# A change to a kernel

A Trainium2 kernel in Tile. Each change is traced through the code before it is run; then its result is given, and at the end why.

## The inputs

From the reference program:

~~~python
D_MODEL = 1024
BATCH = 1
SEQ = 256
DEPTH = 2
D_MIX = D_MODEL
NSA_HEADS = 8
NSA_KV_GROUPS = 2
NSA_HEAD_DIM = 64
NSA_REP = NSA_HEADS // NSA_KV_GROUPS
CMP_BLOCK = 32
CMP_STRIDE = 16
CMP_HIDDEN = 128
SEL_BLOCK = 64
SEL_TOPN = 16
WINDOW = 512
Q_BLOCK = 128
HG_HEADS = 4
HG_DK = 128
HG_DV = 128
HG_CHUNK = 64
D_FF = 2816
ROPE_THETA = 10000.0
EPS = 1e-6
NEG = -1e30
NSA_Q_COLS = NSA_HEADS * NSA_HEAD_DIM
NSA_KV_COLS = NSA_KV_GROUPS * NSA_HEAD_DIM
NSA_GATE_COLS = 3 * NSA_HEADS
HG_K_COLS = HG_HEADS * HG_DK
HG_V_COLS = HG_HEADS * HG_DV
N_IN = NSA_Q_COLS + 6 * NSA_KV_COLS + NSA_GATE_COLS + 2 * HG_K_COLS + 2 * HG_V_COLS
kernel_name = "nsa_hgrn2_macaron_hybrid"
_first_inputs = setup_inputs
_narrow_inputs = setup_inputs
~~~

The reference program's inputs, by name, type and shape:

~~~text
x: float32 [1, 256, 1024]
ffn1_norm: float32 [2, 1024]
ffn1_w_gate: float32 [2, 1024, 2816]
ffn1_w_up: float32 [2, 1024, 2816]
ffn1_w_down: float32 [2, 2816, 1024]
mix_norm: float32 [2, 1024]
w_in: float32 [2, 1024, 3352]
q_norm: float32 [2, 64]
k_norm: float32 [2, 3, 64]
cmp_pos: float32 [2, 2, 32, 64]
cmp_w1: float32 [2, 2, 32, 64, 128]
cmp_w2: float32 [2, 2, 128, 64]
hgrn_lb_logits: float32 [2, 512]
hgrn_out_norm: float32 [2, 128]
w_out: float32 [2, 1024, 1024]
ffn2_norm: float32 [2, 1024]
ffn2_w_gate: float32 [2, 1024, 2816]
ffn2_w_up: float32 [2, 1024, 2816]
ffn2_w_down: float32 [2, 2816, 1024]
~~~

## The kernel

This version passes the check below. Parts that the changes do not touch are left out, as marked.

~~~python
import math
from contextlib import ExitStack
import numpy as np
import concourse.bass as bass
import concourse.tile as tile
from concourse import mybir
from concourse.masks import make_identity
F32 = mybir.dt.float32
F32R = mybir.dt.float32r
U8 = mybir.dt.uint8
AF = mybir.ActivationFunctionType
OP = mybir.AluOpType
AX = mybir.AxisListType
L, S, D, F = 2, 256, 1024, 2816
H, G, R, DH = 8, 2, 4, 64
HH, DK = 4, 128
# ... lines 17 to 44 left out
ORDER = ('q', 'kv', 'kw', 'hf', 'hq', 'hi', 'hg')
# ... lines 46 to 84 left out
class Op:
    def __init__(self, *alts, after=None):
        self.alts, self.after = alts, after
class Task:
    def __init__(self, gen, pen, deps, phase):
        self.gen, self.pen, self.deps, self.phase = gen, pen, list(deps), phase
        self.req = None
# ... lines 92 to 97 left out
class Sched:
    def __init__(self, nc):
        self.nc = nc
        self.free = {"PE": 1.0, "ACT": 1.9, "DVE": 1.0, "POOL": 0.9, "DMA": 0.56}
        self.moved = 0.0
        self.keys, self.slots, self.tasks = {}, {}, []
        self.table = None
        self.cold = 0.0
        self.live = {}
    def spawn(self, gen, pen=0.0, deps=(), phase=None):
# ... lines 108 to 111 left out
        self.tasks.append(t)
# ... lines 113 to 120 left out
    def resolve(self, t):
# ... lines 122 to 137 left out
        elif what == "acq":
            have = self.slots[arg]
# ... lines 140 to 143 left out
            got = [have.pop(0) for _ in range(n)]
# ... lines 145 to 147 left out
        elif what == "rel":
            for x in t.req[2]:
                self.slots[arg].append((x, list(t.deps)))
# ... lines 151 to 156 left out
    def run(self):
        while self.tasks:
# ... lines 159 to 161 left out
            for t in self.tasks:
                if not isinstance(t.req, Op):
                    continue
# ... lines 165 to 200 left out
def size(ap):
    n = 1
    for x in ap.shape[1:]:
        n *= x
    return n
def wait(x):
    return ("wait", x)
def put(x):
    return ("set", x)
def acq(x, n=1):
    return ("acq", x, n)
def rel(x, *objs):
    return ("rel", x, objs)
class Block:
# ... lines 215 to 222 stand in the diff
        super().__init__(tc.nc)
        self.tc, self.io, self.out = tc, io, out
        self.per = ctx.enter_context(tc.tile_pool(name="per", bufs=1))
        psum = ctx.enter_context(tc.tile_pool(name="psum", bufs=1, space=bass.MemoryType.PSUM))
        ctx.enter_context(tc.manual_schedule())
        bank = lambda n: psum.tile([128, 512], F32, name=n)
        for h in range(2):
            self.slots[f"acc{h}"] = [(bank(f"acc{h}{i}"), []) for i in range(2)]
        self.slots["short"] = [(bank(f"short{i}"), []) for i in range(3)]
        self.slots["po"] = [(bank("po"), [])]
        big = lambda n, dt: self.per.tile([128, 2, 512], dt, name=n)
        self.slots["raw"] = [(big(f"raw{i}", F32), []) for i in range(RAW)]
        self.slots["ring"] = [((big(f"hi{i}", F32R), big(f"lo{i}", F32R)), []) for i in range(RING)]
        self.units, self.phases = [], []
        self.raw, self.split_w = {}, {}
        self.used = {}
        self.at = [0, 0]
        self.phase_at = [0, 0]
        self.gain = {}
    def P(self, cost, fn, after=None):
        return Op(("PE", cost, fn, None), after=after)
# ... lines 244 to 248 left out
        return Op(self._act(out, in_, func, k), after=after)
    def copy(self, out, in_, after=None):
        ps = in_psum(in_)
        c = 0.065 + (0.00104 if ps else 0.00052) * size(in_)
        return Op(self._act(out, in_, AF.Copy, {}), ("DVE", c, lambda: self.nc.vector.tensor_copy(out, in_), None), after=after)
    def tt(self, out, a, b, op, pool=False, after=None):
        n = size(out)
        alts = [("DVE", 0.065 + 0.00104 * n, lambda: self.nc.vector.tensor_tensor(out, a, b, op), None)]
        if pool:
            alts.append(("POOL", 0.13 + 0.00213 * n, lambda: self.nc.gpsimd.tensor_tensor(out, a, b, op), None))
        return Op(*alts, after=after)
    def ts(self, out, a, s1, s2=None, op0=OP.mult, op1=None, pool=False, act=False, after=None):
# ... lines 261 to 265 left out
        if pool:
            alts.append(("POOL", 0.1 + (0.0039 if aps else 0.00095) * n, lambda: self.nc.gpsimd.tensor_scalar(out, a, s1, s2, **k), None))
        if act:
            alts.append(self._act(out, a, AF.Copy, dict(scale=s1)))
        return Op(*alts, after=after)
    def V(self, n, fn, after=None, rate=0.00104):
        return Op(("DVE", 0.065 + rate * n, fn, None), after=after)
    def G(self, cost, fn, after=None):
        return Op(("POOL", cost, fn, None), after=after)
    def dma(self, out, in_, nbytes):
        return Op(("DMA", nbytes / 360e3, lambda: self.nc.sync.dma_start(out, in_), None))
    def rsqrt(self, dst, src):
        n = src.shape[1]
        return self.G(0.3 + 0.165 * n, lambda: self.nc.gpsimd.tensor_tensor(dst, src, self.half[:, :n], OP.pow))
    def transposes(self, pairs):
        def fn():
            for o, i in pairs:
                self.nc.tensor.transpose(o, i, self.ident[:i.shape[0], :i.shape[0]])
        return self.P(0.109 * len(pairs), fn)
    def split(self, hi, lo, src):
        yield self.A(hi, src)
        yield self.tt(lo, src, hi.bitcast(F32), OP.subtract)
    def rope_norm(self, st, n):
        yield self.ts(st[:, 1], st[:, 0], 1.0 / n[1], EPS, op0=OP.mult, op1=OP.add)
        yield self.rsqrt(st[:, 0], st[:, 1])
    def load_stream(self):
        for i, u in enumerate(self.units):
            (t,) = yield acq("raw")
            v = t if u.block.wide is None else four(t)
            self.raw[i] = t
            if i < BOOT:
                for k in range(2):
                    for ap, off in u.srcs:
                        n = ap.shape[1]
                        yield self.dma(t[:, k, off:off + n], ap[128 * k:128 * k + 128], 512 * n)
                    yield put(("raw", i, k))
                yield put(("raw", i))
                continue
            for ap, off in u.srcs:
                k, n = ap.shape
                yield self.dma(v[:, :, off:off + n], ap.rearrange("(t p) n -> p t n", p=128), 4 * k * n)
            yield put(("raw", i))
    def hi_stream(self):
        for i, u in enumerate(self.units):
# ... lines 310 to 315 stand in the diff
            if i < BOOT:
                base = self.last_acq
                for t in range(2):
                    yield ("deps", base)
                    yield wait(("raw", i, t))
                    yield self.copy(s[0][:, t], self.raw[i][:, t])
                    yield put(("hi", i, t))
            else:
                yield self.A(s[0][:, :, :n], self.raw[i][:, :, :n])
            yield put(("hi", i))
    def lo_stream(self):
        for i, u in enumerate(self.units):
            self.at_lo = i
            yield ("deps", [])
            if i < BOOT:
                for t in range(2):
                    yield wait(("hi", i, t))
                    hi, lo = self.split_w[i]
                    r = self.raw[i]
                    yield self.tt(lo[:, t], r[:, t], hi[:, t].bitcast(F32), OP.subtract)
                    yield put(("lo", i, t))
                yield put(("lo", i))
# ... lines 338 to 343 stand in the diff
            yield self.tt(lo[:, :, :n], r[:, :, :n], hi[:, :, :n].bitcast(F32), OP.subtract, pool=POOL_LO)
            yield put(("lo", i))
            yield rel("raw", r)
    def prep_pen(self, which):
        lead = getattr(self, which) - max(self.at)
        return PREP[min(max(lead, 0), 3)]
    def stream(self, h):
        for p, (a, b) in enumerate(self.phases):
            self.phase_at[h] = p
            for i in range(a, b):
                u = self.units[i]
                self.at[h] = i
                if u.block.wide is not None:
                    if h:
                        yield wait(("wide", i))
                    else:
                        yield from self.wide_unit(i, u, p)
                    continue
                if i >= BOOT:
                    yield wait(("lo", i))
                if u.need:
                    yield wait(u.need(h))
                k = u.block
                if u.first:
                    (k.ps[h],) = yield acq(f"acc{h}")
                if i < BOOT:
                    yield wait(("lo", i, 0))
                ps, (hi, lo) = k.ps[h], self.split_w[i]
                def mm(t):
# ... lines 373 to 388 stand in the diff
            self.phase_at[h] = p + 1
    def wide_unit(self, i, u, p):
        yield wait(("lo", i))
        for h in range(2):
            yield wait(u.need(h))
        k = u.block
        if u.first:
            (k.ps[0],) = yield acq(f"acc{k.wide}")
        ps = k.ps[0].rearrange("p (c t) -> p c t", c=2)
        hi, lo = (four(x) for x in self.split_w[i])
        f = self.nc.tensor.matmul
        def mm(c, t):
            j = slice(128 * c, 128 * c + 128)
            xh, xl = self.XH[:, u.kt + t], self.XL[:, u.kt + t]
            f(ps[:, c], hi[:, t, j], xh, start=u.first and c == t == 0, stop=False)
            f(ps[:, c], hi[:, t, j], xl, start=False, stop=False)
            f(ps[:, c], lo[:, t, j], xh, start=False, stop=u.last and c == 1 and t == 3)
        def two(c, t):
            mm(c, t)
            mm(c, t + 1)
        for c in range(2):
            for t in (0, 2):
                yield self.P(6 * (0.0025 + 256 / 2400), lambda: two(c, t))
        yield rel("ring", self.split_w.pop(i))
        yield put(("wide", i))
        if u.last:
# ... lines 415 to 424 left out
    def add_phase(self, us, opened):
        a = len(self.units)
        self.units += us
        self.phases.append((a, len(self.units)))
        self.opened.append(opened)
# ... lines 430 to 434 left out
                yield put(("open", p))
                yield wait(lambda: min(self.phase_at) > p and self.live.get(p, 0) == 0)
    def start(self):
        nc, per = self.nc, self.per
        self.X, self.XN, self.ss, self.rs = [], [], [], []
        self.XH, self.XL = (per.tile([128, 8, 256], F32R, name=n) for n in ("xh", "xl"))
        for h in range(2):
            self.X.append(per.tile([128, D], F32, name=f"x{h}"))
            self.XN.append(per.tile([128, D], F32, name=f"xn{h}"))
            self.ss.append(per.tile([128, 2], F32, name=f"ss{h}"))
            self.rs.append(per.tile([128, 2], F32, name=f"rs{h}"))
        self.ident = per.tile([128, 128], F32, name="ident")
        self.identr = per.tile([128, 128], F32R, name="identr")
        self.con = per.tile([128, C_END], F32, name="con")
# ... lines 449 to 455 stand in the diff
        t = lambda shape, name: per.tile(shape, F32, name=name)
        self.lvmask = per.tile([128, len(LEVELS), 64], U8, name="lvmask")
        self.LB, self.OML = t([128, L, HH], "LB"), t([128, L, HH], "OML")
        self.lg, self.lt, self.mx = t([L * HH, 128], "lg"), t([128, L, HH], "lt"), t([128, HH], "lmx")
        self.gq, self.og, self.cg, self.sg = t([128, 4, 64], "gq"), t([128, DK], "og"), t([128, 2, 4, 64], "cg"), t([128, 2, 4, 64], "sgn")
# ... lines 461 to 473 stand in the diff
        def x(h, a, b):
            c = slice(256 * a, 256 * b)
            yield self.dma(self.X[h][:, c], io["x"][0, 128 * h:128 * h + 128, c], (b - a) << 17)
            for i in range(a, b):
                yield put(("x", h, i))
        yield from x(0, 0, 1)
        yield self.dma(self.grow, io["ffn1_norm"][0].rearrange("(k p) -> k p", p=128), 1 << 12)
        yield put("grow")
        self.spawn(self.load_stream())
        for i, h, a, b in BOOT_X:
            yield wait(lambda: ("raw", i) in self.keys or ("raw", 0, i + 1) in self.keys)
            yield from x(h, a, b)
        yield wait(lambda: ("raw", 6) in self.keys)
        yield from self.load_gain(0)
        yield wait(lambda: ("raw", 10) in self.keys)
        yield self.dma(self.con, con, 4 * 128 * C_END)
        yield put("con")
    def boot_pool(self):
        yield self.G(0.6, lambda: make_identity(self.nc, self.ident))
        yield put("ident")
    def first_gain(self):
        yield wait("grow")
        yield wait("ident")
        (pt,) = yield acq("short")
        yield self.transposes([(pt[:, :8], self.grow)])
        yield self.copy(self.gcol, pt[:, :8])
        yield put("gcol")
        yield rel("short", pt)
    def first_turn(self, h, n):
# ... lines 503 to 505 left out
        (pt,) = yield acq("short")
        yield self.transposes([(pt[:, 128 * k:128 * k + 128], self.X[h][:, 256 * n + 128 * k:256 * n + 128 * k + 128]) for k in range(2)])
        yield wait("gcol")
        for k in range(2):
            kt, src = 2 * n + k, pt[:, 128 * k:128 * k + 128]
            g = self.gcol[:, kt:kt + 1]
            hi, lo = (y[:, kt, 128 * h:128 * h + 128] for y in self.XG)
            yield self.A(hi, src, scale=g)
            yield self.V(128, lambda: self.nc.vector.scalar_tensor_tensor(lo, src, g, hi.bitcast(F32), op0=OP.mult, op1=OP.subtract), rate=0.0012)
        yield rel("short", pt)
        yield put(("xg", h, n))
    def first_norm(self, h):
# ... lines 518 to 521 left out
        yield from self.norm(h, 0)
# ... lines 523 to 526 left out
        yield self.dma(g, bass.AP(tensor=ap.tensor, offset=ap.offset + l * D, ap=[[0, 128], [1, D]]), 1 << 19)
        yield put(("gain", i))
    def next_gain(self, i):
        yield wait(("xn", i, 0))
        yield wait(("xn", i, 1))
        if i + 1 < len(self.norms):
            yield from self.load_gain(i + 1)
    def square(self, h, n):
        c = slice(512 * n, 512 * n + 512)
        return self.A(self.XN[h][:, c], self.X[h][:, c], AF.Square, scale=D ** -0.5, accum_out=self.ss[h][:, n:n + 1])
    def resid(self, h, n, ps, k, p):
        c = slice(512 * n, 512 * n + 512)
# ... lines 539 to 543 left out
    def norm(self, h, i):
# ... lines 545 to 550 left out
        for n in range(2):
            c = slice(512 * n, 512 * n + 512)
            toks.append((yield self.V(576, lambda: nc.vector.scalar_tensor_tensor(
# ... lines 554 to 558 left out
    def norm_turn(self, h, i, n):
        (pt,) = yield acq("short")
        yield self.transposes([(pt[:, 128 * k:128 * k + 128], self.XN[h][:, 512 * n + 128 * k:512 * n + 128 * k + 128])
                               for k in range(4)])
        s, c = slice(4 * n, 4 * n + 4), slice(128 * h, 128 * h + 128)
        yield from self.split(self.XH[:, s, c], self.XL[:, s, c], pt.rearrange("p (k t) -> p k t", k=4))
        yield put(("xT", i, h, n))
        yield rel("short", pt)
    def gact(self, h, kt):
        return [x[:, kt, 128 * h:128 * h + 128] for x in self.XG]
    def xact(self, h, kt):
        c = slice(128 * h, 128 * h + 128)
        return self.XH[:, kt, c], self.XL[:, kt, c]
    def ffn(self, l, pre):
        io = self.io
        p = len(self.phases)
        first, final = p == 0, p == 3 * L - 1
        wg, wu, wd = (io[f"{pre}_w_{x}"][l] for x in ("gate", "up", "down"))
        st = {}
        us = []
        def both_done(h, ps):
# ... lines 580 to 582 left out
            if first:
# ... lines 584 to 594 left out
            o = slice(128 * h, 128 * h + 128)
            yield from self.split(st["th"][:, :2, o], st["tl"][:, :2, o], pt[:, :256].rearrange("p (k t) -> p k t", k=2))
            yield put(("h", p, h, 0))
            yield rel("short", pt)
        def wide_gate_done(b):
            def done(ps):
# ... lines 601 to 604 left out
                st["wg", b] = sg
                yield put(("wg", p, b))
            return done
        def wide_up_done(b):
            def done(ps):
                yield wait(("wg", p, b))
                sg = st["wg", b]
                yield self.tt(sg, ps, sg, OP.mult)
                yield rel("acc1", ps)
                s = slice(2 + 2 * b, 4 + 2 * b)
                yield from self.split(st["th"][:, s], st["tl"][:, s], sg.rearrange("p (c t) -> p c t", c=2))
# ... lines 616 to 621 left out
        for k in range(4):
            us.append(Unit(b, 2 * k, [(w[256 * k:256 * k + 256, 0:256], o) for w, o in ((wg, 0), (wu, 256))], k == 0, k == 3,
                           self.gact if first else self.xact, (lambda h, k=k: ("xg", h, k)) if first else xneed(k)))
        for c in range(10):
            for a, (w, d) in enumerate(((wg, wide_gate_done), (wu, wide_up_done))):
                b = Block(512, d(c), wide=a)
                for k in range(2):
                    us.append(Unit(b, 4 * k, [(w[512 * k:512 * k + 512, 256 + 256 * c:512 + 256 * c], 0)], k == 0, k == 1,
                                   None, xneed(2 * k)))
        def down_done(n):
            def done(h, ps):
                if not final:
                    yield from self.resid(h, n, ps, 0.5, p)
                    if n:
                        yield wait(("ss", h, 0, p))
                        yield from self.norm(h, p + 1)
                else:
                    for a, b in ((0, 384), (384, 512)):
                        c = slice(512 * n + a, 512 * n + b)
# ... lines 641 to 645 left out
        act = lambda h, kt: (st["th"][:, kt, 128 * h:128 * h + 128], st["tl"][:, kt, 128 * h:128 * h + 128])
        for n in range(2):
            b = Block(512, down_done(n))
            for k in range(11):
                us.append(Unit(b, 2 * k, [(wd[256 * k:256 * k + 256, 512 * n:512 * n + 512], 0)], k == 0, k == 10, act,
                               lambda h, k=k: ("h", p, h, k)))
        def opened(pool, p):
            self.slots["sg"] = [(pool.tile([128, 512], F32, name=f"sg{i}"), []) for i in range(4)]
            st["th"], st["tl"] = (pool.tile([128, 22, 256], F32R, name=n) for n in ("th", "tl"))
            if first:
# ... lines 656 to 658 left out
        self.add_phase(us, opened)
    def mix_prepare(self, l):
        nc, per, con, io = self.nc, self.per, self.con, self.io
        if l == 0:
            yield wait("con")
            yield self.copy(self.identr, self.ident)
# ... lines 665 to 695 left out
        for h in range(2):
            yield self.G(0.6, lambda: nc.gpsimd.tensor_tensor(cg[:, h], gq, cos[:, h:h + 1].to_broadcast([128, 4, 64]), OP.mult))
            for a in range(2):
                o, i = slice(32 * a, 32 * a + 32), slice(32 - 32 * a, 64 - 32 * a)
                yield self.G(0.4, lambda: nc.gpsimd.tensor_tensor(
                    sg[:, h, :, o], gq[:, :, i], sin[:, h:h + 1, o].to_broadcast([128, 4, 32]), OP.mult))
        (pt,) = yield acq("short")
# ... lines 703 to 706 left out
    def mix(self, l):
        io, nc = self.io, self.nc
        p = len(self.phases)
        w, wo = io["w_in"][l], io["w_out"][l]
        M = {}
        us = []
        A, tt, ts, V, G, P = self.A, self.tt, self.ts, self.V, self.G, self.P
        key = lambda *x: (p,) + x
        sub = lambda gen, **k: self.spawn(gen, phase=p, **k)
        h4 = lambda x: x.rearrange("p (k t) -> p k t", k=HH)
        swap = [(slice(0, 32), slice(32, 64)), (slice(32, 64), slice(0, 32))]
        def blk(c0, n, done):
            b = Block(n, done)
            for k in range(4):
                us.append(Unit(b, 2 * k, [(w[256 * k:256 * k + 256, c0:c0 + n], 0)], k == 0, k == 3, self.xact,
                               lambda h, k=k: ("xT", p, h, k // 2)))
        def wide_blk(c0, done):
            for c in range(2):
                b = Block(512, lambda ps, c=c: done(c, ps), wide=c)
                for k in range(2):
                    us.append(Unit(b, 4 * k, [(w[512 * k:512 * k + 512, c0 + 256 * c:c0 + 256 * c + 256], 0)], k == 0, k == 1,
                                   None, lambda h, k=k: ("xT", p, h, k)))
        def q_task(h, ps):
# ... lines 730 to 732 left out
            (pair,) = yield acq("pth")
            sq, xr, t2 = [x.rearrange("p (n d) -> p n d", d=64) for x in bufs]
            qd = [x.rearrange("p (n a d) -> p n a d", n=4, a=2) for x in pair]
            src = ps.rearrange("p (n d) -> p n d", d=64)
            st = M["qst", h]
            yield A(sq, src, AF.Square)
            yield V(512, lambda: nc.vector.tensor_reduce(st[:, 0], sq, AX.X, OP.add))
            yield from self.rope_norm(st, (H, DH))
            x_ = yield tt(xr, src, st[:, 0, :, None].to_broadcast([128, H, 64]), OP.mult)
            yield rel(f"acc{h}", ps)
            cg = self.cg[:, h, 0:1].to_broadcast([128, H, 64])
            a_ = [(yield tt(sq, xr, cg, OP.mult, pool=True))]
            for o, i in swap:
                a_.append((yield tt(t2[:, :, o], xr[:, :, i], self.sg[:, h, 0:1, o].to_broadcast([128, H, 32]), OP.mult,
                                    pool=True, after=[x_])))
            for b, d in enumerate(qd):
                c = slice(4 * b, 4 * b + 4)
                hi = d[:, :, 0]
                yield tt(sq[:, c], sq[:, c], t2[:, c], OP.add, pool=True, after=a_)
                yield self.copy(hi, sq[:, c])
                yield tt(d[:, :, 1], sq[:, c], hi.bitcast(F32), OP.subtract, pool=True)
                yield put(key("qd", h, b))
                sub(q_turn(h, b, pair, d), deps=self.keys[key("qd", h, b)])
            yield rel("buf", *bufs)
        def q_turn(h, b, pair, d):
            (pt,) = yield acq("short")
            def fn():
                for k in range(4):
                    nc.tensor.transpose(pt[:, 128 * k:128 * k + 128].bitcast(F32R), d[:, k].rearrange("p a d -> p (a d)"),
                                        self.identr)
            yield P(0.24, fn)
            yield put(key("qt", h, b))
            if key("qt", h, 1 - b) in self.keys:
                yield wait(key("qt", h, 1 - b))
                yield rel("pth", pair)
            yield self.copy(M["qs", h][:, 4 * b:4 * b + 4], h4(pt))
# ... lines 769 to 776 stand in the diff
            M["kbufs", h] = [kr, ka]
            kr = kr[:, :384].rearrange("p (a g d) -> p a g d", a=3, g=2)
            ka = ka.rearrange("p (n a d) -> p n a d", n=4, a=2)
            M["kr", h], M["ka", h] = kr, ka
            yield wait("padded")
            p4 = ps.rearrange("p (a g d) -> p a g d", a=4, g=2)
            yield A(kr[:, 0:2], p4[:, 0::2])
            for a in range(2):
                yield A(ka[:, 2:4, a], p4[:, 1])
            yield put(key("kv", h))
            yield from values(h, 0, p4[:, 3])
            yield rel(f"acc{h}", ps)
            yield put(key("v", h, 0))
        def kw_task(h, ps):
# ... lines 791 to 800 left out
            yield from values(h, 1, p3[:, 1])
            yield rel(f"acc{h}", ps)
            yield put(key("v", h, 1))
        def gates_task(h):
            gt = M["gt", h]
            yield from small_sigmoid(gt.rearrange("p a b -> p (a b)"), gt.rearrange("p a b -> p (a b)"), 1.0)
# ... lines 807 to 809 left out
        def k_task(h):
# ... lines 811 to 816 left out
            st = M["kst", h]
            yield A(n6(sq), n6(kr), AF.Square)
            yield V(384, lambda: nc.vector.tensor_reduce(st[:, 0], n6(sq), AX.X, OP.add))
            yield from self.rope_norm(st, (6, DH))
            x_ = yield tt(n6(kr), n6(kr), st[:, 0, :, None].to_broadcast([128, 6, 64]), OP.mult)
            a_ = []
            for g in range(2):
                x, y, z = kr[:, :, g], t2[:, :, g], sq[:, :, g]
                for o, i in swap:
                    a_.append((yield tt(y[:, :, o], x[:, :, i], self.sg[:, h, 1:4, o], OP.mult, pool=True, after=[x_])))
                a_.append((yield tt(z, x, self.cg[:, h, 1:4], OP.mult, pool=True, after=[x_])))
            ends = []
            for y, c in ((kb, slice(2, 6)), (ka[:, 0:2], slice(0, 2))):
                yield tt(y[:, :, 0], n6(sq)[:, c], n6(t2)[:, c], OP.add, pool=True, after=a_)
                ends.append((yield self.copy(y[:, :, 1], y[:, :, 0])))
            sub(k_turn(h, bufs, kb), deps=[ends[0]])
            sub(c_turn(h), deps=[ends[1]])
            M["kbufs", h].append(None)
        def k_turn(h, bufs, kb):
# ... lines 836 to 839 left out
            for b, o in ((0, K_SEL[h]), (1, K_WIN[h])):
                yield from self.split(kh[:, :, o:o + 128], kl[:, :, o:o + 128], p4[:, b])
# ... lines 842 to 845 left out
        def c_turn(h):
# ... lines 847 to 850 left out
            a_ = yield self.copy(ce[0:64, :, 64 * h:64 * h + 64], p4[0:64, :, :, 0], after=[t_])
            b_ = yield self.copy(ce[64:128, :, 64 * h:64 * h + 64], p4[64:128, :, :, 1], after=[t_])
# ... lines 853 to 866 left out
        def compress_task():
# ... lines 868 to 873 left out
            for kind in range(2):
                for part in range(2):
# ... lines 876 to 878 left out
                    for g in range(2):
                        ends.append((yield tt(y[:, g, :16 - part], x[:, g, part:],
                                              pz[:, None, :].to_broadcast([128, 16 - part, 8]), OP.add, pool=True)))
                    if part:
                        ends.append((yield G(0.1, lambda: nc.gpsimd.memset(y[:, :, 15], 0.0))))
# ... lines 884 to 886 left out
            for j in range(8):
# ... lines 888 to 893 left out
                yield P(0.29, fn)
            yield rel("buf", *cab, *M["w1b"])
            hs, a, b, gv = M["hs"], M["gla"], M["glb"], M["gv"]
            yield self.copy(hs, pa[:, :128])
            yield rel("short", pa)
            (pt,) = yield acq("short")
            yield P(0.214, lambda: nc.tensor.matmul(pt[:, :64], hs, self.con[:, C_SEL:C_SEL + 64], start=True, stop=True))
# ... lines 901 to 905 left out
            yield from small_sigmoid(b, b, 2.0 * math.sqrt(2.0 / math.pi))
            yield tt(a, a, b, OP.mult)
            for g in range(2):
                yield V(64, lambda: nc.vector.tensor_copy(gv[:, g, :, 0:16], a[:, None, 32 + 16 * g:48 + 16 * g].to_broadcast([128, 4, 16])))
            (pt,) = yield acq("short")
            def fn():
                nc.tensor.matmul(pt[:, :32], self.w2[:, 0:2].rearrange("p a d -> p (a d)"), a[:, 0:32], start=True, stop=True)
                for g in range(2):
                    nc.tensor.matmul(pt[:, 64 + 64 * g:128 + 64 * g], gv[:, g].rearrange("p a b -> p (a b)"), self.w2[:, 2],
                                     start=True, stop=True)
            yield P(0.65, fn)
            kh, vcb = M["kh"], M["vcb"]
            yield from self.split(kh[:, :, K_CMP:K_CMP + 16], kh[:, :, K_CMP + 16:K_ALL], pt[:, :32].rearrange("p (g n) -> p g n", g=2))
            yield put(key("cmp"))
            p3 = pt[:, 64:192].rearrange("p (g d) -> p g d", g=2)
            for s in range(4):
                r = slice(32 * s, 32 * s + 32)
                o = 64 * (s % 2)
                yield self.copy(vcb[r, :, s // 2, o:o + 64], p3[r])
            yield put(key("vcb"))
            yield rel("short", pt)
        def small_sigmoid(dst, src, k):
            yield ts(dst, src, -k, LARGE, op0=OP.mult, op1=OP.min)
# ... lines 929 to 931 left out
        def attend_task(h, g):
# ... lines 933 to 939 left out
                b2 = [x.rearrange("p (a n) -> p a n", a=2) for x in bufs]
                pr = [b2[r // 2][:, r % 2] for r in range(R)]
                tiles = [(0, 0), (128, 2)]
            else:
                part = (0, 512, [(0, 0, 256, cm[:, 128:384]), (1, 256, 256, cm[:, 0:256])])
                pr = bufs
                tiles = [(0, 1), (128, 0), (256, 2), (384, 3)]
            (mx,) = yield acq("mx")
            tag = (h, g)
            yield put(key("at", *tag))
            deps = self.keys[key("at", *tag)]
            for r in range(R):
                sub(head_task(h, g, r, part, pr, mx), deps=deps, pen=STEP["g"] * (2 * h + g) + STEP["r"] * r)
            for r in range(R):
# ... lines 954 to 960 stand in the diff
                sub(turn_task(h, g, i, so, pr), deps=deps, pen=STEP["g"] * (2 * h + g) + STEP["r"] * i)
# ... lines 962 to 978 stand in the diff
            pct = M["pct", h, g]
            def fn():
                for k in range(2):
                    nc.tensor.matmul(po[:, 128 * k:128 * k + 128], vcb[:, g, k], pct, start=False, stop=(k == 1))
# ... lines 983 to 989 stand in the diff
            qs, kh, kl, gt = M["qs", h], M["kh"], M["kl"], M["gt", h]
            mxr, smr = mx[:, 0, r], mx[:, 1, r]
            a, b, segs = part
            (ps,) = yield acq("short")
            def fn():
                nc.tensor.matmul(ps[:, :b - a], qs[:, R * g + r], kh[:, g, a:b], start=True, stop=False)
                nc.tensor.matmul(ps[:, :b - a], qs[:, R * g + r], kl[:, g, a:b], start=False, stop=True)
            yield P(2 * (b - a) / 2400 + 0.005, fn)
            for br, o, n, mask in segs:
                yield V(n, lambda: nc.vector.tensor_tensor_reduce(pr[r][:, o:o + n], ps[:, o:o + n], mask, 1.0, -BIG, OP.add, OP.max,
                                                                  mxr[:, br:br + 1]))
            yield rel("short", ps)
            yield ts(mxr, mxr, -SCALE, pool=True)
            for br, o, n, mask in segs:
                x = pr[r][:, o:o + n]
                yield A(x, x, AF.Exp, bias=mxr[:, br:br + 1], scale=SCALE, accum_out=smr[:, br:br + 1])
            yield V(2, lambda: nc.vector.reciprocal(smr, smr))
            yield tt(smr, smr, gt[:, R * g + r, 1:3], OP.mult, pool=True)
            ends = []
            for br, o, n, mask in segs:
                x = pr[r][:, o:o + n]
                ends.append((yield ts(x, x, smr[:, br:br + 1], act=True)))
            yield ("deps", ends)
            yield put(key("pr", h, g, r))
# ... lines 1014 to 1022 stand in the diff
            yield wait(key("cmp"))
            qs, kh, kl, gt = M["qs", h], M["kh"], M["kl"], M["gt", h]
            cp = self.con[:, C_CP + 16 * h:C_CP + 16 * h + 16]
            (pc,) = yield acq("pc")
            (mx,) = yield acq("mx")
            (ps,) = yield acq("short")
            p4 = ps[:, :32 * R].rearrange("p (r a n) -> p r a n", a=2, n=16)
            def fn():
                for r in range(R):
                    nc.tensor.matmul(ps[:, 32 * r:32 * r + 32], qs[:, R * g + r], kh[:, g, K_CMP:K_CMP + 32], start=True, stop=True)
            yield P(0.334, fn)
            x = pc[:, :, 0:16]
            m = mx[:, 0].rearrange("p a b -> p (a b)")[:, :R]
            sm = mx[:, 1].rearrange("p a b -> p (a b)")[:, :R]
            yield V(64, lambda: nc.vector.tensor_tensor(x, p4[:, :, 0], cp[:, None, :].to_broadcast([128, R, 16]), OP.add))
# ... lines 1038 to 1040 left out
            yield tt(x, x, m[:, :, None].to_broadcast([128, R, 16]), OP.subtract, pool=True)
# ... lines 1042 to 1045 left out
            yield tt(x, x, sm[:, :, None].to_broadcast([128, R, 16]), OP.mult, pool=True)
# ... lines 1047 to 1051 left out
            yield self.copy(pct, pt[:, :128])
# ... lines 1053 to 1059 left out
        def f_task(c, ps):
# ... lines 1061 to 1067 left out
            for j in range(2):
                k = 2 * c + j
                toks.append((yield ts(M["KK"][:, :, k], e4[:, j], self.OML[:, l, k:k + 1], self.LB[:, l, k:k + 1], op0=OP.mult, op1=OP.add)))
# ... lines 1071 to 1073 left out
        def log_task(h):
            for c in range(2):
                yield wait(key("fb", c))
            p_, s_, kk = M["P", h], M["S", h], M["kk", h]
# ... lines 1078 to 1086 left out
            d_ = yield G(0.46, lambda: nc.gpsimd.memset(s_, 0.0))
# ... lines 1088 to 1098 left out
        def hi_task(h, ps):
            yield wait(("open", p))
            yield self.copy(M["V", h], ps)
            yield put(key("hv", h))
            yield rel(f"acc{h}", ps)
        def hg_task(h, ps):
# ... lines 1105 to 1109 left out
            yield tt(h4(x), h4(x), self.og[:, None, :].to_broadcast([128, HH, 128]), OP.mult, pool=True)
# ... lines 1111 to 1114 left out
        def level_task(h):
# ... lines 1116 to 1118 left out
            p_, s_, kk, q, ad = M["P", h], M["S", h], M["kk", h], M["Q", h], M["ad", h]
            yield put(key("lv0", h))
            base = list(self.keys[key("lv0", h)])
            z_ = yield G(0.25, lambda: nc.gpsimd.memset(ad, 0.0))
            sub(products(h, 0, kk, q, None), deps=base + [z_])
            prev = base
            for i, hh in enumerate(LEVELS[1:] + [64]):
                (x,) = yield acq("hx")
                x = h4(x)
# ... lines 1128 to 1133 left out
                if hh == 1:
                    a_ = yield self.copy(xl, kl, after=prev + got)
# ... lines 1136 to 1142 left out
                e_ = yield tt(sl, sl, pr[:, :, hh - 1:hh].to_broadcast([128, n, hh]), OP.add, pool=True, after=prev + [a_])
                f_ = yield tt(pr, pr, pl[:, :, hh - 1:hh].to_broadcast([128, n, hh]), OP.add, pool=True, after=prev + [b_, e_])
# ... lines 1145 to 1154 left out
        def products(h, i, a, b, x):
# ... lines 1156 to 1168 left out
            def fn():
                for k in range(HH):
                    for c in range(2):
                        o = slice(64 * c, 64 * c + 64)
                        nc.tensor.matmul(rows(p3[o, k]), a[:, k, o], right(b[:, k, o]), start=True, stop=True, tile_position=(0, 64 * c))
            yield P(0.68, fn)
# ... lines 1175 to 1178 left out
            yield V(HH * n, lambda: nc.vector.copy_predicated(ad4, right(self.lvmask[:, i])[:, None].to_broadcast(shape), p4))
            yield put(key("ad", h, i))
            yield rel("short", pt)
        def last_product(h, x):
# ... lines 1183 to 1188 left out
            t_ = yield P(0.445, fn)
# ... lines 1190 to 1192 left out
            z_ = yield G(0.25, lambda: nc.gpsimd.memset(at[64:128, :, 0:64], 0.0))
            a_ = yield self.copy(at[0:64, :, 64:128], p3[0:64])
            yield rel("short", pt)
            yield wait(key("ad", h, len(LEVELS) - 1))
            b_ = yield self.copy(at[0:64, :, 0:64], ad[0:64])
            c_ = yield self.copy(at[64:128, :, 64:128], ad[64:128])
            yield ("deps", [z_, a_, b_, c_])
            yield put(key("lv", h))
        def out_task(h):
# ... lines 1202 to 1204 left out
            if h:
# ... lines 1206 to 1209 left out
                yield P(0.86, fn)
                ax = M["ax"]
                yield self.copy(ax, h4(pt))
                yield rel("short", pt)
            (po,) = yield acq("po")
            def fn():
                for k in range(HH):
                    c = slice(128 * k, 128 * k + 128)
                    nc.tensor.matmul(po[:, c], at[:, k], M["V", h][:, c], start=True, stop=not h)
                    if h:
                        nc.tensor.matmul(po[:, c], ax[:, k], M["V", 0][:, c], start=False, stop=True)
            yield P(0.86 * (1 + h), fn)
            o, st = M["o", h], M["ost", h]
            yield A(o, h4(po), AF.Square)
            yield V(512, lambda: nc.vector.tensor_reduce(st[:, 0], o, AX.X, OP.add))
            yield from self.rope_norm(st, (HH, DK))
            yield tt(o, h4(po), st[:, 0, :, None].to_broadcast([128, HH, 128]), OP.mult)
# ... lines 1227 to 1235 stand in the diff
               "hi": (2328, 512, hi_task), "hg": (2840, 512, hg_task)}
        for name in ORDER:
            (blk if len(fns[name]) == 3 else wide_blk)(*fns[name])
        n_in = len(us)
        def out_done(n):
            def done(h, ps):
                yield from self.resid(h, n, ps, 1.0, p)
                if n:
                    yield wait(("ss", h, 0, p))
# ... lines 1245 to 1262 stand in the diff
            M["kh"], M["kl"] = T([128, 2, K_ALL], "kh", F32R), T([128, 2, K_CMP], "kl", F32R)
            M["hs"], M["gla"], M["glb"] = T([128, 128], "hs"), T([128, 64], "gla"), T([128, 64], "glb")
            M["ce"] = h4(T([128, 512], "ce"))
            M["KK"] = T([128, 2, HH, 128], "kk")
# ... lines 1267 to 1273 stand in the diff
                M["ad", h] = T([128, HH, 64], f"ad{h}")
                M["P", h], M["S", h], M["kk", h], M["Q", h] = pp[:, h], ss[:, h], M["KK"][:, h], M["QQ"][:, h]
                M["G2", h] = T([128, 512], f"G{h}")
                M["V", h] = self.XN[1][:, 512 * h:512 * h + 512]
# ... lines 1278 to 1284 stand in the diff
            for h in range(2):
                for g in range(2):
                    sub(attend_task(h, g), pen=STEP["g"] * (2 * h + g))
                sub(log_task(h), pen=STEP["h"] * h)
                sub(level_task(h), pen=STEP["h"] * h)
                sub(out_task(h), pen=STEP["h"] * h)
        self.add_phase(us, opened)
    def phase_done_in(self, h):
        return self.at[h] >= self.in_end
    def build(self):
        self.start()
        self.opened = []
        self.norms = []
        for l in range(L):
# ... lines 1299 to 1302 left out
        self.at_hi = self.at_lo = 0
# ... lines 1304 to 1310 left out
        self.spawn(self.hi_stream(), pen=lambda: self.prep_pen("at_hi"))
# ... lines 1312 to 1320 left out
def kernel(**inputs):
    import concourse.bacc as _bacc
    from concourse.bass_utils import run_bass_kernel_spmd as _run
    nc = _bacc.Bacc("TRN2", target_bir_lowering=False, num_devices=1)
    arrays, io = {}, {}
    for name in _INS:
        a = np.ascontiguousarray(inputs[name])
        arrays[f"in_{name}_dram"] = a
        io[name] = nc.dram_tensor(f"in_{name}_dram", a.shape, mybir.dt.from_np(a.dtype), kind="ExternalInput").ap()
    c = constants()
    arrays["in_const_dram"] = c
    io["const"] = nc.dram_tensor("in_const_dram", c.shape, F32, kind="ExternalInput").ap()
# ... lines 1333 to 1337 left out
~~~

## The check

Each version is built for the chip and then run in the instruction-level simulator with its race detector on. The run must end, and the outputs must be finite and agree with the reference within bounds. A version can fail by a data race, a semaphore race, a deadlock, NaN or inf, wrong values, a read of memory that it has not written, or a refusal by the build. The simulator fills memory that was never written with NaN and refuses most reads of bytes that still belong to an earlier tile. Tile gives a tile its slot at its first write; tiles of one tag take their slots in the order in which the code first writes them, while other ready work may be reordered; a deadlock over slots is found when the kernel is built. The race detector takes semaphore waits and drains, with what follows from them, as order. Queue order serves between TensorE's matmuls and transposes, except in the row-tile case below; on another engine it does not order a compute instruction's write after an earlier compute instruction's read, whatever the distance. It also counts as data races, when nothing orders them, two engines on one PSUM bank and 32-partition quadrant, reads included; two matmuls from different row tiles of one tiling mode into one bank and quadrant; and two Pool instructions in which different Q7 cores both read or both write the same 16 partitions, the cores being counted from each operand's start partition. A wait on an engine's compute instruction covers its earlier compute instructions. Most reads of SBUF or PSUM bytes last written under another tensor's name are refused, padding included.

## Change 1, to the kernel above

~~~diff
--- before.py
+++ after.py
@@ -215,8 +215,8 @@
     def __init__(self, n, done, wide=None):
         self.n, self.done, self.wide, self.ps = n, done, wide, {}
 class Unit:
-    def __init__(self, block, kt, srcs, first, last, act, need):
-        self.block, self.kt, self.srcs = block, kt, srcs
+    def __init__(self, block, kt, srcs, first, last, act, need, whole=False):
+        self.block, self.kt, self.srcs, self.whole = block, kt, srcs, whole
         self.first, self.last, self.act, self.need = first, last, act, need
 class Trunk(Sched):
     def __init__(self, ctx, tc, io, out):
@@ -310,6 +310,10 @@
             self.at_hi = i
             if i >= BOOT:
                 yield wait(("raw", i))
+            if u.whole:
+                self.split_w[i] = self.raw.pop(i), None
+                yield put(("hi", i))
+                continue
             (s,) = yield acq("ring")
             self.split_w[i] = s
             n = u.block.n
@@ -338,6 +342,9 @@
                 yield rel("raw", self.raw.pop(i))
                 continue
             yield wait(("hi", i))
+            if u.whole:
+                yield put(("lo", i))
+                continue
             hi, lo = self.split_w[i]
             n = u.block.n
             r = self.raw.pop(i)
@@ -373,16 +380,23 @@
                     ah, al = u.act(h, u.kt + t)
                     st, sp = u.first and t == 0, u.last and t == 1
                     f = self.nc.tensor.matmul
+                    if u.whole:
+                        f(ps[:, :k.n], ah, hi[:, t, :k.n], start=st, stop=sp)
+                        return
                     f(ps[:, :k.n], ah, hi[:, t, :k.n], start=st, stop=False)
                     f(ps[:, :k.n], ah, lo[:, t, :k.n], start=False, stop=False)
                     f(ps[:, :k.n], al, hi[:, t, :k.n], start=False, stop=sp)
                 for t in range(2):
                     if i < BOOT:
                         yield wait(("lo", i, t))
-                    yield self.P(3 * (0.0025 + k.n / 2400), lambda: mm(t))
+                    yield self.P((4 if u.whole else 3) * (0.0025 + k.n / 2400), lambda: mm(t))
                 self.used[i] = self.used.get(i, 0) + 1
                 if self.used[i] == 2:
-                    yield rel("ring", self.split_w.pop(i))
+                    x = self.split_w.pop(i)
+                    if u.whole:
+                        yield rel("raw", x[0])
+                    else:
+                        yield rel("ring", x)
                 if u.last:
                     yield put(("mm", id(k), h))
                     self.spawn(k.done(h, ps), phase=p, deps=self.keys[("mm", id(k), h)])
@@ -449,7 +463,7 @@
         self.half = per.tile([128, 8], F32, name="half")
         self.grow, self.gcol = per.tile([8, 128], F32, name="grow"), per.tile([128, 8], F32, name="gcol")
         nc.vector.memset(self.half, -0.5)
-        self.padded = [per.tile([128, 4, 320], F32R, name=n) for n in ("vh", "vl")]
+        self.padded = [per.tile([128, 4, 320], F32, name="vh")]
         self.padded += [per.tile([128, 2, 4, 32], F32, name="gv"), per.tile([128, 2, 2, 128], F32, name="vcb")]
         self.pcs = [per.tile([128, R, 32], F32, name=f"pc{i}") for i in range(2)]
         self.gains = [per.tile([128, D], F32, name="gain")]
@@ -461,13 +475,11 @@
         self.posr, self.pos, self.w2 = t([32, 128], "posr"), t([128, 2, 2, 8], "pos"), t([128, 3, 64], "w2")
     def pad(self):
         nc = self.nc
-        vh, vl, gv, vcb = self.padded
+        v, gv, vcb = self.padded
         for t in [gv, vcb] + self.pcs:
             yield self.G(0.25, lambda: nc.gpsimd.memset(t, 0.0))
-        z = vcb[:, 0:1, 0, :64].to_broadcast([128, 4, 64])
-        for v in (vh, vl):
-            for o in (0, 128, 256):
-                yield self.G(0.97, lambda: nc.gpsimd.tensor_copy(v[:, :, o:o + 64], z))
+        for o in (0, 128, 256):
+            yield self.G(0.4, lambda: nc.gpsimd.memset(v[:, :, o:o + 64], 0.0))
         yield put("padded")
     def boot(self):
         io, con = self.io, self.io["const"]
@@ -769,8 +781,7 @@
             yield rel("short", pt)
             yield put(key("q", h, b))
         def values(h, br, src):
-            c = lambda v: v[:, 2 * br + h, 64:].rearrange("p (g d) -> p g d", g=2)[:, :, :64]
-            yield from self.split(c(M["vh"]), c(M["vl"]), src)
+            yield self.copy(M["vh"][:, 2 * br + h, 64:].rearrange("p (g d) -> p g d", g=2)[:, :, :64], src)
         def kv_task(h, ps):
             yield wait(("open", p))
             kr, ka = yield acq("buf", 2)
@@ -954,7 +965,7 @@
                 yield wait(key("pr", h, g, r))
             yield rel("mx", mx)
             (po,) = yield acq("po")
-            vh, vl, vcb = M["vh"], M["vl"], M["vcb"]
+            vh, vcb = M["vh"], M["vcb"]
             yield put(key("po", *tag))
             deps = self.keys[key("po", *tag)]
             for i, (so, vi) in enumerate(tiles):
@@ -962,17 +973,14 @@
             for i, (so, vi) in enumerate(tiles):
                 yield wait(key("pt", h, g, i))
                 yield wait(key("v", vi % 2, vi // 2))
-                th, tl = M["pt", h, g, i]
+                th = M["pt", h, g, i]
                 def pv(e):
                     o = 64 + 128 * g - 64 * e
                     c = slice(256 * e, 256 * e + 256)
-                    f = nc.tensor.matmul
-                    f(po[:, :256], vh[:, vi, o:o + 128], th[:, c], start=(i == 0 and e == 0), stop=False)
-                    f(po[:, :256], vl[:, vi, o:o + 128], th[:, c], start=False, stop=False)
-                    f(po[:, :256], vh[:, vi, o:o + 128], tl[:, c], start=False, stop=False)
+                    nc.tensor.matmul(po[:, :256], vh[:, vi, o:o + 128], th[:, c], start=(i == 0 and e == 0), stop=False)
                 for e in range(2):
-                    yield P(0.33, lambda: pv(e))
-                yield rel("pth", (th, tl))
+                    yield P(0.45, lambda: pv(e))
+                yield rel("pf", th)
             yield rel("buf", *bufs)
             yield wait(key("pct", h, g))
             yield wait(key("vcb"))
@@ -983,7 +991,7 @@
             yield P(0.43, fn)
             yield rel("pct", pct)
             s = slice(2 * g, 2 * g + 2)
-            yield from self.split(M["ah", h][:, s], M["al", h][:, s], po[:, :256].rearrange("p (k t) -> p k t", k=2))
+            yield self.copy(M["ah", h][:, s], po[:, :256].rearrange("p (k t) -> p k t", k=2))
             yield put(key("att", h, g))
             yield rel("po", po)
         def head_task(h, g, r, part, pr, mx):
@@ -1014,9 +1022,9 @@
         def turn_task(h, g, i, so, pr):
             (pt,) = yield acq("short")
             yield self.transposes([(pt[:, 128 * k:128 * k + 128], pr[r][:, so:so + 128]) for k, r in enumerate((0, 2, 1, 3))])
-            ((th, tl),) = yield acq("pth")
-            yield from self.split(th, tl, pt)
-            M["pt", h, g, i] = th, tl
+            (th,) = yield acq("pf")
+            yield self.copy(th, pt)
+            M["pt", h, g, i] = th
             yield put(key("pt", h, g, i))
             yield rel("short", pt)
         def cmp_task(h, g):
@@ -1227,9 +1235,7 @@
             yield rel("po", po)
             yield tt(o, o, h4(M["G2", h]), OP.mult)
             pt = yield from turn4(o.rearrange("p k v -> p (k v)"))
-            yield wait(lambda: self.phase_done_in(h))
-            c = slice(128 * h, 128 * h + 128)
-            yield from self.split(self.XH[:, 4:8, c], self.XL[:, 4:8, c], h4(pt))
+            yield self.copy(M["oh", h], h4(pt))
             yield put(key("ho", h))
             yield rel("short", pt)
         fns = {"q": (0, 512, q_task), "kv": (512, 512, kv_task), "kw": (1024, 280, kw_task), "hq": (1304, hq_task), "hf": (1816, f_task),
@@ -1245,18 +1251,19 @@
                     yield from self.norm(h, p + 1)
             return done
         bs = [Block(512, out_done(n)) for n in range(2)]
-        act = lambda h, kt: self.xact(h, kt) if kt > 3 else (M["ah", h][:, kt], M["al", h][:, kt])
+        act = lambda h, kt: (M["oh", h][:, kt - 4] if kt > 3 else M["ah", h][:, kt], None)
         for ni, (part, n) in enumerate(OUT_ORDER):
             for k in (2 * part, 2 * part + 1):
                 need = (lambda h, k=k: key("att", h, k)) if part == 0 else (lambda h: key("ho", h))
                 first = k == 2 * part and part == OUT_ORDER[0][0]
                 last = k == 2 * part + 1 and part == OUT_ORDER[-1][0]
-                us.append(Unit(bs[n], 2 * k, [(wo[256 * k:256 * k + 256, 512 * n:512 * n + 512], 0)], first, last, act, need))
+                us.append(Unit(bs[n], 2 * k, [(wo[256 * k:256 * k + 256, 512 * n:512 * n + 512], 0)], first, last, act, need, True))
         def opened(pool, p):
             T = lambda shape, name, dt=F32: pool.tile(shape, dt, name=name)
             self.in_end = self.phases[p][0] + n_in
             self.slots["buf"] = [(T([128, 512], f"buf{i}"), []) for i in range(NBUF)]
             self.slots["hx"] = [(T([128, 512], f"hx{i}"), []) for i in range(4)]
+            self.slots["pf"] = [(T([128, 512], f"pf{i}"), []) for i in range(2)]
             self.slots["pth"] = [((T([128, 512], f"pth{i}", F32R), T([128, 512], f"ptl{i}", F32R)), []) for i in range(2)]
             self.slots["pct"] = [(T([128, 128], f"pct{i}"), []) for i in range(2)]
             self.slots["mx"] = [(T([128, 2, R, 2], f"mx{i}"), []) for i in range(4)]
@@ -1267,7 +1274,7 @@
             pp, ss = T([128, 2, HH, 128], "P"), T([128, 2, HH, 128], "S")
             M["QQ"] = self.XN[0].rearrange("p (h k t) -> p h k t", h=2, k=HH)
             for h in range(2):
-                M["ah", h], M["al", h] = T([128, 4, 128], f"ah{h}", F32R), T([128, 4, 128], f"al{h}", F32R)
+                M["ah", h], M["oh", h] = T([128, 4, 128], f"ah{h}"), T([128, 4, 128], f"oh{h}")
                 M["qs", h] = T([128, H, 128], f"qs{h}", F32R)
                 M["qst", h], M["kst", h], M["ost", h] = T([128, 2, H], f"qst{h}"), T([128, 2, 6], f"kst{h}"), T([128, 2, HH], f"ost{h}")
                 M["gt", h] = T([128, H, 3], f"gt{h}")
@@ -1278,7 +1285,7 @@
             M["at", 0], M["at", 1] = M["P", 0], M["S", 1]
             M["o", 0], M["o", 1] = M["kk", 0], M["kk", 1]
             M["ax"] = M["Q", 1]
-            M["vh"], M["vl"], M["gv"], M["vcb"] = self.padded
+            M["vh"], M["gv"], M["vcb"] = self.padded
             self.slots["pc"] = [(x, []) for x in self.pcs]
             sub(load_w1())
             sub(compress_task())
~~~

### Trace

1. Hunks, in order.
 - `Unit` gains `whole=False`.
 - `hi_stream`: whole units store `(raw, None)` in `split_w`, put "hi" and take no ring slot.
 - `lo_stream`: whole units put "lo" without a subtract and without releasing raw.
 - `stream`: one matmul per t instead of three; the raw slot is released after both halves.
 - `start`: "vh" becomes F32 and "vl" goes. `pad`: three memsets on vh replace six copies.
 - `values`: one copy into vh.
 - `attend_task`: one matmul per (i, e); slot tag "pf" replaces "pth"; ah is written by one copy.
 - `turn_task`: acquires "pf", one copy from pt.
 - `out_task`: writes `M["oh", h]` instead of XH/XL and drops the `phase_done_in` wait.
 - `act` returns `(oh or ah, None)`; the output-projection units pass `True`.
 - `opened`: two "pf" tiles; ah and oh in F32; the unpack has three names.

2. Constructor. The only call with the eleventh field is `Unit(bs[n], 2 * k, [...], first, last, act, need, True)`, whose positional order matches `block, kt, srcs, first, last, act, need, whole`. Its block is `Block(512, out_done(n))`, so `wide` is None and `stream` takes the ordinary path, never `wide_unit`.

3. Does a whole unit's weight reach the matmul with an order on its DMA? For i >= BOOT, `yield wait(("raw", i))` stands before the new branch. `self.raw.pop(i), None` forms the tuple; "hi" is put. `lo_stream` passes `wait(("hi", i))`, sees `u.whole` and puts "lo" without reading `self.raw[i]`, so the earlier pop raises no KeyError. `stream` then does `wait(("lo", i))` and unpacks `(hi, lo)` as (raw, None). The matmul is therefore emitted after the DMA, and Tile adds the semaphore from the accesses. The output projection sits in phase 1 or later, behind all of the first feed-forward units; BOOT units are the opening ones, with `("raw", 10)` the largest boot index named. The BOOT value itself is left out.

4. Contents of the raw tile. `load_stream` writes `v[:, :, off:off+n]` from `wo[256k:256k+256, 512n:...]` as "(t p) n -> p t n": partition p, slot t holds row 256k+128t+p. For k=0 the matmul uses act kt 0 and 1; for k=3 it uses 6 and 7. All 512 columns of both t are written, and `hi[:, t, :512]` reads exactly those. No unwritten byte is read.

5. Operands. `(M["oh", h][:, kt - 4] if kt > 3 else M["ah", h][:, kt], None)` parses as a pair whose first member is conditional. kt=3 gives ah[:, 3], kt=4 gives oh[:, 0], kt=7 gives oh[:, 3]; each is F32 [128,128]. Moving operand raw F32 [128,512], output one bank of 512 fp32. Both are SBUF and of one dtype; the Trainium skill allows a moving operand of 128×512 for all dtypes and an output of one bank. The kernel already multiplies F32 by F32 in `compress_task` (`hs` by `self.con`).

6. Accumulation flags. `st` is true only for u.first with t=0, `sp` only for u.last with t=1; the single matmul carries both, where previously the first and last of three did. The n=0 and n=1 groups, interleaved by OUT_ORDER, lie in separate acc banks, so neither clear reaches the other.

7. Slot release. On the second use `x = self.split_w.pop(i)`; whole gives `rel("raw", x[0])`, where `resolve` appends the tile itself to `slots["raw"]`, the same kind of object as in `lo_stream`. The other branch releases the (hi, lo) tuple as before. Each raw is released once: `lo_stream` continues before its own release.

8. Can raw slots now deadlock? Raw is acquired in unit order by one stream. Eight whole units (two n, four k) may hold slots until `key("att", h, k)` or `key("ho", h)`. Those come from attention and recurrence tasks, which depend on projections with smaller unit indices, whose raws were acquired earlier. A later unit waiting for a slot is never needed by an earlier one. A lead of stream 0 over stream 1 holds a slot until stream 1 uses it, but stream 1 waits, among others, on its own att/ho and on wide units of earlier indices. Closed, whatever RAW is.

9. Padding. `self.padded` now holds vh, gv, vcb: three entries, and both `v, gv, vcb = self.padded` and `M["vh"], M["gv"], M["vcb"] = self.padded` unpack three. vh columns 0:64, 128:192, 256:320 are zeroed by Pool memsets in SBUF. `values` writes from column 64: 256 columns as two groups of 128, the first 64 of each, giving 64:128 and 192:256. All 320 columns are covered. The `wait("padded")` stays in `kv_task`, and the pads are disjoint from values. The Pool memsets all start at partition 0, so core shares coincide.

10. PV matmul. For g=1, e=0: o=192, columns 192:320; e=1: o=128, columns 128:256. In bounds and written. `th[:, c]` with c=0:256 and 256:512 from a [128,512] tile fully copied from pt, whose four 128-column transposes fill 512. `start` at i=0, e=0 clears the bank; `po[:, :256]` is written by all of them, and the pct matmuls then accumulate at `start=False`, stop at k=1. The dropped terms were the low parts of an F32R split; F32 operands keep the whole value, so precision does not drop.

11. "pf" slots. Two tiles, four turns per attend. Could turns 2 and 3 take both while attend waits on pt 0? Turns are spawned in i order with `pen=...+ STEP["r"] * i`, with identical deps, and only after `acq("po")`, a single slot, so just one attend has turns live. "pf" has no other user, whereas "pth" was also taken by `q_task`. Contention has shrunk. `acq` yields a one-element list, `(th,)` unpacks it, and `rel("pf", th)` puts the same object back. A turn holding "short" while it waits for "pf" is freed by pv, which needs only pt and v; `values` uses no "short". Closed, with the printed penalties as the ordering.

12. Output copies. `self.copy(M["ah", h][:, s], po[:, :256]...)` is [128,2,128] to [128,2,128], ACT or DVE reading PSUM, with att put after it and `rel("po")` last. `self.copy(M["oh", h], h4(pt))` is [128,4,128] on both sides. A 4-byte source and SBUF target are legal on either engine.

13. Does removing `wait(lambda: self.phase_done_in(h))` expose anything? That wait kept XH's upper half from being overwritten while input units still read it through `xact` or `wide_unit`. The new target oh is private to the phase pool, and the next writer of XH is `norm_turn` of the next phase, reached from `out_done` after stream h has issued all output units, hence after every input unit. `resid` writing XN is reached through the same last unit as before, since output units always follow input units. The full body of `resid` is left out. oh itself survives: a phase ends at `min(self.phase_at) > p` with no live task.

14. Space. Per pool: vl goes, 4·320·4 = 5120 bytes less. Mix pool: pf adds 2·2048 = 4096; al becomes oh at equal size. The mix phase ends 1024 bytes lower and the feed-forward phase 5120 lower.

15. Leftover names. Printed uses of `M["vl"]` and `M["al"]` are all replaced; "pth" keeps its slots for `q_task` and `q_turn`. Some mix lines are left out and none printed reads the removed names.

16. Weighing. The riskiest new access is the matmul read of the raw tile until both halves finish, against the next DMA into that slot; `rel("raw", x[0])` only after `self.used[i] == 2` closes it, and Tile orders the overwrite. No fault was found; the remaining doubt lies in slot scheduling and omitted lines. The forecast is a pass.

Verdict before the run: it passes the check (chance of passing: 86 in 100).

### Result

The version passed the check. It also gave the right result on a Trainium2 chip.

## Why change 1 passed

A near version was refused by the build:

~~~text
ValueError: Not enough space for pool "phase1" with 97 kb per partition, max_allocated=0 in MemoryType.SB. There was 96.5625 kb per partition left
  Pool allocated at kernel.py:448
  line 1342, in kernel: with tile.TileContext(nc) as tc, ExitStack() as ctx:
~~~

From that version to this one:

~~~diff
--- before.py
+++ after.py
@@ -291,11 +291,5 @@
     def load_stream(self):
         for i, u in enumerate(self.units):
-            if u.whole:
-                yield wait(lambda: self.at_hi >= i)
-                (s,) = yield acq("ring")
-                self.split_w[i] = s
-                t = s[0].bitcast(F32)
-            else:
-                (t,) = yield acq("raw")
+            (t,) = yield acq("raw")
             v = t if u.block.wide is None else four(t)
             self.raw[i] = t
@@ -318,4 +312,5 @@
                 yield wait(("raw", i))
             if u.whole:
+                self.split_w[i] = self.raw.pop(i), None
                 yield put(("hi", i))
                 continue
@@ -387,5 +382,5 @@
                     f = self.nc.tensor.matmul
                     if u.whole:
-                        f(ps[:, :k.n], ah, hi[:, t, :k.n].bitcast(F32), start=st, stop=sp)
+                        f(ps[:, :k.n], ah, hi[:, t, :k.n], start=st, stop=sp)
                         return
                     f(ps[:, :k.n], ah, hi[:, t, :k.n], start=st, stop=False)
@@ -398,5 +393,9 @@
                 self.used[i] = self.used.get(i, 0) + 1
                 if self.used[i] == 2:
-                    yield rel("ring", self.split_w.pop(i))
+                    x = self.split_w.pop(i)
+                    if u.whole:
+                        yield rel("raw", x[0])
+                    else:
+                        yield rel("ring", x)
                 if u.last:
                     yield put(("mm", id(k), h))
@@ -1265,5 +1264,5 @@
             self.slots["buf"] = [(T([128, 512], f"buf{i}"), []) for i in range(NBUF)]
             self.slots["hx"] = [(T([128, 512], f"hx{i}"), []) for i in range(4)]
-            self.slots["pf"] = [(T([128, 512], f"pf{i}"), []) for i in range(3)]
+            self.slots["pf"] = [(T([128, 512], f"pf{i}"), []) for i in range(2)]
             self.slots["pth"] = [((T([128, 512], f"pth{i}", F32R), T([128, 512], f"ptl{i}", F32R)), []) for i in range(2)]
             self.slots["pct"] = [(T([128, 128], f"pct{i}"), []) for i in range(2)]
~~~

The tightest place is SBUF space in the mix phase. `self.slots["pf"]` adds `T([128, 512], f"pf{i}")` tiles of 512·4 = 2048 bytes per partition to that phase's pool. Dropping "vl" from `self.padded` frees 4·320·4 = 5120 bytes, and `oh` takes the place of `al` at equal size.

With `for i in range(2)` the new tiles cost 4096 bytes, so the mix phase ends 1024 bytes lower than in the kernel before the change.

The near version has `range(3)`, and the message gives "97 kb" asked against "96.5625 kb per partition left", a shortfall of 0.4375 KiB. One tile fewer makes the request 95 KiB, which leaves 1.5625 KiB. The other differing lines change which existing slots the whole units use and allocate nothing.

The rule comes from the message: a pool must fit in the bytes left per partition.

The raw path holds separately. `rel("raw", x[0])` runs only once `self.used[i] == 2`, so the slot returns after both halves have issued their matmuls, and `wait(("raw", i))` stands before the handover. The near version's build refusal says nothing about its own ring path, which was not run.

The trace in hindsight. The forecast was right. Step 14 decided the place where the near version failed: 5120 bytes freed against 4096 added, 1024 net, which agrees with the message once one 2 KiB tile is removed.

Step 2 is false at "the eleventh field": `whole` is the eighth argument of `Unit`, after `block, kt, srcs, first, last, act, need`. Its conclusion on positional order stands.

Step 11 is false at "four turns per attend" for one branch: there is one turn per entry of `tiles`, and the branch with `tiles = [(0, 0), (128, 2)]` has two, which the two "pf" tiles hold at once. For the branch with four, step 11 rested on a guess: the STEP values behind "the printed penalties" and most of the scheduler are left out. The pass settles that doubt for this build, as it does the body of `resid` left open in step 13. Step 8 argues from acquisition order and needs no RAW value.

To carry over. When a change swaps split tiles for whole ones, add up in bytes what each phase's pool gains and what the permanent pool gives back, since one extra 2 KiB slot can exceed the space. When a loaded tile goes straight to the matmul, check that its slot is released only after every reader has issued.
